# Spreading the decode rows' top-256 rounds over the prompt attention loop on the Vector engine

A Trainium2 kernel in raw Bass, reviewed for correctness before it was run.

## The reference

~~~python
import math
import jax, jax.numpy as jnp
from jax import lax
import numpy as np
D_MODEL = 1024
BATCH = 1
SEQ = 1024
DEPTH = 1
DEC_BATCH = 8
DEC_SEQ = 1
PAST_LEN = 2048
PAGE_SIZE = 128
POOL_WIDTH = D_MODEL // 2
POOL_WINDOWS = (2, 4, 8, 16)
POOL_GROUPS = 4
POOL_GROUP_DIM = POOL_WIDTH // POOL_GROUPS
POOL_BUF = 15
N_HEADS = 8
N_KV_HEADS = 4
HEAD_DIM = 64
GROUP = N_HEADS // N_KV_HEADS
ATTN_WIDTH = N_HEADS * HEAD_DIM
KV_WIDTH = N_KV_HEADS * HEAD_DIM
IDX_HEADS = 4
IDX_DIM = 64
TOPK_MAX = 256
Q_BLOCK = 128
N_BUCKETS = 32
MAX_DISTANCE = 128
D_FF = -(-(8 * D_MODEL) // (3 * 256)) * 256
EPS = 1e-6
IN_SPLITS = (POOL_WIDTH, ATTN_WIDTH, KV_WIDTH, KV_WIDTH, IDX_HEADS * IDX_DIM, IDX_DIM, IDX_HEADS, 2 * D_MODEL)
IN_WIDTH = POOL_WIDTH + ATTN_WIDTH + 2 * KV_WIDTH + IDX_HEADS * IDX_DIM + IDX_DIM + IDX_HEADS + 2 * D_MODEL
kernel_name = 'hybrid_pool_dsa_decoder_step'
def rms_norm(x, g):
    xf = x.astype(jnp.float32)
    xf = xf * lax.rsqrt(jnp.mean(xf * xf, axis=-1, keepdims=True) + EPS)
    return xf.astype(x.dtype) * g
def project_in(x, ln1, w_in):
    B, S = x.shape[:2]
    z = jnp.einsum('bsd,de->bse', rms_norm(x, ln1), w_in)
    offs = np.cumsum((0,) + IN_SPLITS)
    u, q, k, v, qi, ki, wi, gates = [z[..., offs[i]:offs[i + 1]] for i in range(len(IN_SPLITS))]
    q = q.reshape(B, S, N_HEADS, HEAD_DIM)
    k = k.reshape(B, S, N_KV_HEADS, HEAD_DIM)
    v = v.reshape(B, S, N_KV_HEADS, HEAD_DIM)
    qi = qi.reshape(B, S, IDX_HEADS, IDX_DIM)
    return u, q, k, v, qi, ki, wi, gates
def pool_mixer(u_ext, n_prev, pos0, pool_w, pool_scale):
    T = u_ext.shape[1] - n_prev
    pos = pos0 + jnp.arange(T, dtype=jnp.int32)
    outs = []
    for gi, w in enumerate(POOL_WINDOWS):
        ug = u_ext[..., gi * POOL_GROUP_DIM:(gi + 1) * POOL_GROUP_DIM].astype(jnp.float32)
        cs = jnp.cumsum(ug, axis=1)
        lagged = jnp.pad(cs, ((0, 0), (w, 0), (0, 0)))[:, :cs.shape[1]]
        win = (cs - lagged)[:, n_prev:]
        count = jnp.minimum(w, pos + 1).astype(jnp.float32)
        d = win / count[None, :, None] - ug[:, n_prev:]
        outs.append(jnp.einsum('btc,ce->bte', d.astype(u_ext.dtype), pool_w[gi]))
    return jnp.concatenate(outs, axis=-1) * pool_scale
def rel_bucket(dist):
    max_exact = N_BUCKETS // 2
    d = jnp.maximum(dist, 1).astype(jnp.float32)
    large = max_exact + (jnp.log(d / max_exact) / math.log(MAX_DISTANCE / max_exact)
                         * (N_BUCKETS - max_exact)).astype(jnp.int32)
    return jnp.where(dist < max_exact, dist, jnp.minimum(large, N_BUCKETS - 1))
def indexer_select(qi, wi, ki, q_pos, k_pos, n_top):
    s = jnp.einsum('bqhd,bld->bqhl', qi.astype(jnp.float32), ki.astype(jnp.float32)) * IDX_DIM ** -0.5
    w = wi.astype(jnp.float32) * IDX_HEADS ** -0.5
    score = jnp.einsum('bqh,bqhl->bql', w, jax.nn.relu(s))
    score = jnp.where((k_pos[None, :] <= q_pos[:, None])[None], score, -jnp.inf)
    return lax.top_k(score, n_top)[1]
def attend(q, k_sel, v_sel, sel_pos, q_pos, rel_bias):
    B, Q = q.shape[:2]
    K = sel_pos.shape[-1]
    qg = q.reshape(B, Q, N_KV_HEADS, GROUP, HEAD_DIM)
    logits = jnp.einsum('bqcgd,bqkcd->bqcgk', qg, k_sel).astype(jnp.float32) * HEAD_DIM ** -0.5
    dist = q_pos[None, :, None] - sel_pos
    bias = rel_bias[rel_bucket(jnp.maximum(dist, 0))].astype(jnp.float32)
    bias = jnp.moveaxis(bias.reshape(B, Q, K, N_KV_HEADS, GROUP), 2, -1)
    valid = (dist >= 0)[:, :, None, None, :]
    probs = jax.nn.softmax(jnp.where(valid, logits + bias, -jnp.inf), axis=-1)
    out = jnp.einsum('bqcgk,bqkcd->bqcgd', probs.astype(v_sel.dtype), v_sel)
    return out.reshape(B, Q, ATTN_WIDTH)
def prompt_sparse_attention(q, k, v, qi, ki, wi, rel_bias):
    B, S = q.shape[:2]
    n_top = min(TOPK_MAX, S // 4)
    n_blk = S // Q_BLOCK
    k_pos = jnp.arange(S, dtype=jnp.int32)
    def to_blocks(a):
        return jnp.moveaxis(a.reshape((B, n_blk, Q_BLOCK) + a.shape[2:]), 1, 0)
    def one_block(args):
        qb, qib, wib, start = args
        q_pos = start + jnp.arange(Q_BLOCK, dtype=jnp.int32)
        idx = indexer_select(qib, wib, ki, q_pos, k_pos, n_top)
        k_sel = jax.vmap(lambda kb, ib: kb[ib])(k, idx)
        v_sel = jax.vmap(lambda vb, ib: vb[ib])(v, idx)
        return attend(qb, k_sel, v_sel, idx, q_pos, rel_bias)
    starts = jnp.arange(n_blk, dtype=jnp.int32) * Q_BLOCK
    out = lax.map(one_block, (to_blocks(q), to_blocks(qi), to_blocks(wi), starts))
    return jnp.moveaxis(out, 0, 1).reshape(B, S, ATTN_WIDTH)
def sample_sparse_attention(q, k_new, v_new, qi, ki_new, wi, cache_k, cache_v, cache_idx_k, page_table, rel_bias):
    B, T = q.shape[:2]
    n_past = page_table.shape[1] * PAGE_SIZE
    L = n_past + T
    n_top = min(TOPK_MAX, L // 4)
    ki_past = cache_idx_k[page_table].reshape(B, n_past, IDX_DIM)
    ki_all = jnp.concatenate([ki_past.astype(ki_new.dtype), ki_new], axis=1)
    q_pos = n_past + jnp.arange(T, dtype=jnp.int32)
    k_pos = jnp.arange(L, dtype=jnp.int32)
    idx = indexer_select(qi, wi, ki_all, q_pos, k_pos, n_top)
    in_past = (idx < n_past)[..., None, None]
    pidx = jnp.minimum(idx, n_past - 1)
    phys = jnp.take_along_axis(page_table, (pidx // PAGE_SIZE).reshape(B, -1), axis=1).reshape(pidx.shape)
    off = pidx % PAGE_SIZE
    nidx = jnp.clip(idx - n_past, 0, T - 1)
    k_sel = jnp.where(in_past, cache_k[phys, off].astype(k_new.dtype), jax.vmap(lambda kb, ib: kb[ib])(k_new, nidx))
    v_sel = jnp.where(in_past, cache_v[phys, off].astype(v_new.dtype), jax.vmap(lambda vb, ib: vb[ib])(v_new, nidx))
    return attend(q, k_sel, v_sel, idx, q_pos, rel_bias)
def merge_ffn(x, a_pool, a_attn, gates, w_pool_proj, w_attn_proj, w_out, ln2, w_gate_up, w_down):
    g = jax.nn.sigmoid(gates.astype(jnp.float32)).astype(x.dtype)
    m = (g[..., :D_MODEL] * jnp.einsum('bsc,cd->bsd', a_pool, w_pool_proj)
         + g[..., D_MODEL:] * jnp.einsum('bsc,cd->bsd', a_attn, w_attn_proj))
    h = x + jnp.einsum('bsd,de->bse', m, w_out)
    f = jnp.einsum('bsd,df->bsf', rms_norm(h, ln2), w_gate_up)
    return h + jnp.einsum('bsf,fd->bsd', jax.nn.silu(f[..., :D_FF]) * f[..., D_FF:], w_down)
def setup_inputs(seed: int = 0) -> dict:
    key = jax.random.key(seed)
    ks = jax.random.split(key, 20)
    n_pages = PAST_LEN // PAGE_SIZE
    n_phys = (DEC_BATCH * n_pages * 5) // 4
    def nrm(k, shape, scale):
        return jax.random.normal(k, shape, jnp.float32) * scale
    perm = jax.random.permutation(ks[0], n_phys)
    page_table = perm[:DEC_BATCH * n_pages].reshape(DEC_BATCH, n_pages).astype(jnp.int32)
    return {
        'x_prompt': nrm(ks[1], (BATCH, SEQ, D_MODEL), 1.0),
        'x_sample': nrm(ks[2], (DEC_BATCH, DEC_SEQ, D_MODEL), 1.0),
        'cache_k': nrm(ks[3], (DEPTH, n_phys, PAGE_SIZE, N_KV_HEADS, HEAD_DIM), 1.0),
        'cache_v': nrm(ks[4], (DEPTH, n_phys, PAGE_SIZE, N_KV_HEADS, HEAD_DIM), 1.0),
        'cache_idx_k': nrm(ks[5], (DEPTH, n_phys, PAGE_SIZE, IDX_DIM), 1.0),
        'state_pool': nrm(ks[6], (DEPTH, DEC_BATCH, POOL_BUF, POOL_WIDTH), 1.0),
        'page_table': page_table,
        'ln1': 1.0 + nrm(ks[7], (DEPTH, D_MODEL), 0.05),
        'w_in': nrm(ks[8], (DEPTH, D_MODEL, IN_WIDTH), D_MODEL ** -0.5),
        'pool_w': nrm(ks[9], (DEPTH, POOL_GROUPS, POOL_GROUP_DIM, POOL_GROUP_DIM), POOL_GROUP_DIM ** -0.5),
        'pool_scale': 1.0 + nrm(ks[10], (DEPTH, POOL_WIDTH), 0.1),
        'w_pool_proj': nrm(ks[11], (DEPTH, POOL_WIDTH, D_MODEL), POOL_WIDTH ** -0.5),
        'w_attn_proj': nrm(ks[12], (DEPTH, ATTN_WIDTH, D_MODEL), ATTN_WIDTH ** -0.5),
        'w_out': nrm(ks[13], (DEPTH, D_MODEL, D_MODEL), D_MODEL ** -0.5),
        'ln2': 1.0 + nrm(ks[14], (DEPTH, D_MODEL), 0.05),
        'w_gate_up': nrm(ks[15], (DEPTH, D_MODEL, 2 * D_FF), D_MODEL ** -0.5),
        'w_down': nrm(ks[16], (DEPTH, D_FF, D_MODEL), D_FF ** -0.5),
        'rel_bias': nrm(ks[17], (N_BUCKETS, N_HEADS), 0.5),
        'ln_final': 1.0 + nrm(ks[18], (D_MODEL,), 0.05),
    }
def reference(x_prompt, x_sample, cache_k, cache_v, cache_idx_k, state_pool, page_table, ln1, w_in, pool_w,
              pool_scale, w_pool_proj, w_attn_proj, w_out, ln2, w_gate_up, w_down, rel_bias, ln_final):
    n_past = page_table.shape[1] * PAGE_SIZE
    hp, hs = x_prompt, x_sample
    kp, vp, kip, pp, ksm, vsm, kism, psm = [], [], [], [], [], [], [], []
    for l in range(DEPTH):
        u, q, k, v, qi, ki, wi, gates = project_in(hp, ln1[l], w_in[l])
        a_pool = pool_mixer(u, 0, 0, pool_w[l], pool_scale[l])
        a_attn = prompt_sparse_attention(q, k, v, qi, ki, wi, rel_bias)
        kp.append(k); vp.append(v); kip.append(ki); pp.append(u[:, -POOL_BUF:])
        hp = merge_ffn(hp, a_pool, a_attn, gates, w_pool_proj[l], w_attn_proj[l], w_out[l], ln2[l], w_gate_up[l], w_down[l])
        u, q, k, v, qi, ki, wi, gates = project_in(hs, ln1[l], w_in[l])
        u_ext = jnp.concatenate([state_pool[l].astype(u.dtype), u], axis=1)
        a_pool = pool_mixer(u_ext, POOL_BUF, n_past, pool_w[l], pool_scale[l])
        a_attn = sample_sparse_attention(q, k, v, qi, ki, wi, cache_k[l], cache_v[l], cache_idx_k[l], page_table, rel_bias)
        ksm.append(k); vsm.append(v); kism.append(ki); psm.append(u_ext[:, -POOL_BUF:])
        hs = merge_ffn(hs, a_pool, a_attn, gates, w_pool_proj[l], w_attn_proj[l], w_out[l], ln2[l], w_gate_up[l], w_down[l])
    y_prompt = rms_norm(hp, ln_final)
    y_sample = rms_norm(hs, ln_final)
    new_k_prompt = jnp.stack(kp)
    new_v_prompt = jnp.stack(vp)
    new_idx_k_prompt = jnp.stack(kip)
    new_pool_prompt = jnp.stack(pp)
    new_k_sample = jnp.stack(ksm)
    new_v_sample = jnp.stack(vsm)
    new_idx_k_sample = jnp.stack(kism)
    new_pool_sample = jnp.stack(psm)
    return (y_prompt, y_sample, new_k_prompt, new_v_prompt, new_idx_k_prompt, new_pool_prompt,
            new_k_sample, new_v_sample, new_idx_k_sample, new_pool_sample)
_drawn_inputs = setup_inputs
def setup_inputs(seed=0):
    import zlib
    import numpy as np
    out = dict(_drawn_inputs(seed))
    spreads = {}
    factors = {}
    for name, (base, spread) in spreads.items():
        noise = np.random.default_rng([zlib.crc32(name.encode()), seed]).standard_normal(out[name].shape)
        drawn = base * np.exp(spread * noise) if base else spread * noise
        out[name] = __import__('jax').numpy.asarray(drawn.astype(out[name].dtype))
    for name, factor in factors.items():
        out[name] = (out[name] * factor).astype(out[name].dtype)
    return out
~~~

## The kernel before

This version passed the check below.

Parts that the change does not touch are left out, as marked.

~~~python
import math
from contextlib import ExitStack
import concourse.bass as bass
from concourse import mybir
F32 = mybir.dt.float32
F32R = mybir.dt.float32r
I32 = mybir.dt.int32
ALU = mybir.AluOpType
ACT = mybir.ActivationFunctionType
AX = mybir.AxisListType
P = 128
D = 1024
SEQ = 1024
NB = 8
TOK = SEQ + NB
KD = D // P
NCH = 3
CH = TOK // NCH
PW = 512
NG = 4
POOLBUF = 15
NH, NKV, HD = 8, 4, 64
IH = 4
TOPK = 256
PAGE = 128
NPAGES = 16
PAST = NPAGES * PAGE
SR = P // NPAGES
KR = PAST // P
DFF = 2816
NF = DFF // P
EPS = 1e-6
NBLK = SEQ // P
NT = NBLK + 1
C_U, C_Q, C_K, C_QI, C_G = 0, 512, 1024, 1536, 1860
NKVC = 2 * NKV * HD
NIDX = IH * HD + HD + IH
FIRST_TOPK = TOPK // P
NEG = -1.0e30
NONCAUSAL = -2.9e38
TAKEN = -3.0e38
NBUCKETS, MAXDIST = 32, 128
RW = 384
# ... lines 44 to 47 left out
def rows(t):
    return P if t < NBLK else NB
def head_tile(h):
    g, r = divmod(h, 4)
# ... lines 52 to 60 left out
def decoder_layer(nc, x_prompt, x_sample, cache_k, cache_v, cache_idx_k, state_pool, page_table, ln1, w_in,
# ... lines 62 to 78 left out
    bias_rows = nc.dram_tensor("bias_rows", [NH, P, RW], F32).ap()
# ... lines 80 to 86 left out
    with ExitStack() as outer:
        def sb_in(ctx, name, shape, dt=F32):
            return ctx.enter_context(nc.sbuf_tensor(name, shape, dt))
        def sem_in(ctx, name):
            return ctx.enter_context(nc.semaphore(name))
        ps = outer.enter_context(nc.psum_tensor("banks", [P, 8, 512], F32))
# ... lines 93 to 103 left out
        Z = sb_in(middle, "Z", [P, KD * TOK])
        M = Z[:, :].rearrange("p (k n) -> p k n", k=KD)
        qT = sb_in(middle, "qT", [P, 4, TOK])
        with ExitStack() as ctx:
# ... lines 108 to 114 left out
            UW = 16 + TOK
            UD = sb("UD", [P, NG * UW + NG * TOK])
            U = UD[:, 0:NG * UW].rearrange("p (g n) -> p g n", g=NG)
            Dp = UD[:, NG * UW:NG * UW + NG * TOK].rearrange("p (g n) -> p g n", g=NG)
            aP = UD[:, 0:NG * TOK].rearrange("p (g n) -> p g n", g=NG)
            T = UD[:, NG * UW:NG * UW + NH * 256].rearrange("p (h n) -> p h n", h=NH)
# ... lines 121 to 123 left out
            I = sb("I", [P, 3 * TOK])
            qiT = I[:, 0:2 * TOK].rearrange("p (k n) -> p k n", k=2)
            kiT = I[:, 2 * TOK:3 * TOK]
            S = I[0:64, 0:PAST + 1]
            lens = [(i + 1) * P for i in range(NBLK)]
            offs = [sum(lens[:i]) for i in range(NBLK)]
            SC = sb("SC", [P, sum(lens)])
            scs = [SC[:, offs[i]:offs[i] + lens[i]] for i in range(NBLK)]
            ss = sb("ss", [NB, PAST + 1])
            big = sb("big", [P, 2, KD, P])
            small = sb("small", [P, 2, 4, P])
            W = sb("W", [P, 4352])
# ... lines 136 to 140 left out
            KT = W[:, 0:2048].rearrange("p (b n) -> p b n", b=4)
# ... lines 142 to 146 left out
            PT = W[:, 0:KR * 64].rearrange("p (r n) -> p r n", r=KR)
            ZI = sb("ZI", [P, 576])
            ZQ = sb("ZQ", [P, 2, 576])
# ... lines 150 to 154 left out
            stat = sb("stat", [P, 3, NT])
            top8 = sb("top8", [P, 8])
            qid = small[0:NB, 1, :, :].rearrange("p k n -> p (k n)").rearrange("p (h f d) -> p h f d", h=IH, f=2)
            zw = sb("zw", [NB, 64])
# ... lines 159 to 164 left out
            R = sb("R", [64, RW])
# ... lines 166 to 187 left out
            idx_ready = sem("idx_ready"); relu_done = sem("relu_done"); score_step = sem("score_step"); causal_done = sem("causal_done")
            top_max = sem("top_max"); top_taken = sem("top_taken"); mask_ready = sem("mask_ready")
            rowid_ready = sem("rowid_ready")
            kid_in = [sem(f"kid_in{b}") for b in range(2)]
# ... lines 192 to 212 left out
            U_ITEMS, Q_ITEMS = 4, 4
            NRND = TOPK // 8
            N_CONST_DMA = 3 + 2 * NB
            UNITS = NBLK * NH
            PTB = [-(-(i + 1) // 4) for i in range(NBLK)]
# ... lines 218 to 225 left out
            def _(sp):
# ... lines 227 to 230 left out
                for t in range(3, NT):
                    sp.wait_ge(xT_ready, 2 * (t - 3) + 2)
                    sp.dma_start(x_ring[0:rows(t), t % 3, :], xp[tile_cols(t), :] if t < NBLK else xs)\
                        .then_inc(x_in[t % 3], 16)
                sp.dma_start(st_nat, state_pool[0].rearrange("b t c -> (b t) c")).then_inc(st_in, 16)
# ... lines 236 to 268 left out
            def _(pe):
# ... lines 270 to 310 left out
                n = 0
                for i in range(FIRST_TOPK, NBLK):
                    for h in range(IH):
                        half = slice(h % 2 * HD, h % 2 * HD + HD)
# ... lines 315 to 451 left out
                def times_values(n):
                    i, h = divmod(n, NH)
                    t, f = head_tile(h)
                    wait_pt_evac(pe, pt_base(n + 1) if n + 1 < UNITS else pt_base(n) + PTB[i])
                    if h == 0 and i:
                        pe.wait_ge(o_evac, i)
# ... lines 458 to 469 left out
                logits(0)
                for n in range(UNITS):
                    if n + 1 < UNITS:
                        logits(n + 1)
                    transpose_probs(n)
                    if n:
                        times_values(n - 1)
                    if n >= NH and n % NH == 1:
                        transpose_out(n // NH - 1)
                times_values(UNITS - 1)
                transpose_out(NBLK - 1)
                pe.wait_ge(logit_done, UNITS)
                wait_pt_evac(pe, pt_base(UNITS - 1) + PTB[-1])
                pe.wait_ge(mask_ready, NBLK - FIRST_TOPK + 1)
                ss_r = ss[:, 0:PAST].rearrange("b (p r) -> b r p", r=KR)
                for rc in range(4):
                    mm(ps[0:64, rc, :], e8[:, :], ss_r[:, 4 * rc:4 * rc + 4, :], start=True, stop=True)
                mm(ps[0:64, 4, 0:1], e8[:, :], ss[:, PAST:PAST + 1], start=True, stop=True).then_inc(sm_ready, 1)
                pe.wait_ge(sm_step, 8)
                pe.wait_ge(aT_evac, NBLK)
                mm(ps[0:NB, 5, 0:64], e8p[:, :], ident[0:64, 0:64], start=True, stop=True)
                for r in range(KR):
# ... lines 492 to 494 left out
                for b in range(NB):
                    pe.wait_ge(v_in[b % 2], 16 * (b // 2 + 1))
                    for g in range(2):
                        out = ps[:, 0, (2 * b + g) * 4:(2 * b + g) * 4 + 4]
                        for r in range(KR):
                            at = r * 256 + g * P
                            mm(out, v_ring[:, b % 2, at:at + P], PT[:, r, 8 * b + 4 * g:8 * b + 4 * g + 4], start=r == 0, stop=False)
                        last = mm(out, vN[0:NB, NBLK, g * P:(g + 1) * P], pd[:, 8 * b + 4 * g:8 * b + 4 * g + 4], start=False, stop=True)
                    last.then_inc(v_used, 1)
            @block.gpsimd
            def _(pool):
# ... lines 506 to 511 left out
                gp.memset(e8t[:, :], 1.0)
                gp.memset(SC[:, 0:offs[FIRST_TOPK]], 0.0)
                gp.memset(U[:, :, 0:16], 0.0)
                gp.memset(R[:, :], 0.0)
# ... lines 516 to 528 left out
                gp.affine_select(out=e8t[:, :], in_=e8t[:, :], compare_op=ALU.is_ge, fill=0.0, base=NH - 1,
                                 pattern=[[NH, NB]], channel_multiplier=-1).then_inc(consts_made, 1)
                for i in range(FIRST_TOPK):
                    d = scs[i][:, i * P:(i + 1) * P]
                    gp.affine_select(out=d, in_=d, compare_op=ALU.is_ge, fill=NEG, base=0, pattern=[[-1, P]],
                                     channel_multiplier=1).then_inc(consts_made, 1)
# ... lines 535 to 543 left out
                for b in range(NB):
                    if b < 2:
                        if b == 0:
                            pool.wait_ge(relu_done, IH * (NBLK - FIRST_TOPK))
                            pool.wait_ge(score_step, IH * (NBLK - FIRST_TOPK))
                    else:
                        pool.wait_ge(kid_used, b - 1)
                    gp.indirect_dma_start(kid[:, b % 2, :], None, i_rows, bass.IndirectOffsetOnAxis(rowid[:, b:b + 1], 0))\
                        .then_inc(kid_in[b % 2], 16)
                    if b == 0:
                        for i in range(FIRST_TOPK, NBLK):
                            pool.wait_ge(score_step, IH * (i - FIRST_TOPK + 1))
                            d = scs[i][:, i * P:(i + 1) * P]
                            gp.affine_select(out=d, in_=d, compare_op=ALU.is_ge, fill=NONCAUSAL, base=0, pattern=[[-1, P]],
                                             channel_multiplier=1).then_inc(causal_done, 1)
                        for f in range(2):
                            gp.tensor_tensor(zw[:, f * 32:(f + 1) * 32].rearrange("b (c h) -> b c h", c=NB),
                                             ident[0:NB, 0:NB].unsqueeze(2).to_broadcast([NB, NB, IH]),
                                             wiN[0:NB, NBLK, :].unsqueeze(1).to_broadcast([NB, NB, IH]), ALU.mult).then_inc(zw_made, 1)
                def load_k(b):
                    if b >= 2:
# ... lines 565 to 619 left out
                load_v(0)
                pool.wait_ge(qk_ready, UNITS)
                for b in range(1, NB):
                    load_v(b)
            @block.scalar
            def _(act):
                A = nc.scalar.activation
# ... lines 627 to 641 left out
                def natural_out(t):
# ... lines 643 to 653 left out
                    act.wait_ge(nat_evac, t + 1)
                    dst = [a[tile_cols(t), :] for a in (nk_p, nv_p, ni_p)] if t < NBLK else [nk_s, nv_s, ni_s]
                    act.dma_start(dst[0], kst[0:r, b, 0:256]).then_inc(nat_out[b], 16)
                    act.dma_start(dst[1], vN[0:r, t, :]).then_inc(nat_out[b], 16)
# ... lines 658 to 665 left out
                n = 0
                for i in range(FIRST_TOPK, NBLK):
                    for h in range(IH):
                        act.wait_ge(idx_ready, n + 1)
# ... lines 670 to 696 left out
                for f in range(2):
                    A(ss[:, 0:PAST].rearrange("b (p r f) -> b f r p", f=2, p=P)[:, f],
                      flat(4 + 2 * f)[0:NB].rearrange("b (r p) -> b r p", p=P), ACT.Copy)
                A(ss[:, PAST:PAST + 1], ps[0:NB, 0, 0:1], ACT.Copy).then_inc(ss_ready, 1)
                act.sem_inc(uq_evac, 6)
                act.sem_inc(g_evac, 3)
# ... lines 703 to 705 left out
                    for s in range(2):
                        for c in range(NCH):
                            act.wait_ge(uq_ready, it * 6 + (3 * s + c + 1))
                            A(U[:, bass.ds(it * 2 + s, 1), 16 + c * CH:16 + (c + 1) * CH].rearrange("p a c -> p (a c)"),
                              ps[:, 3 * s + c, 0:CH], ACT.Copy).then_inc(uq_evac, 1)
                act.wait_ge(stT_ready, 1)
                A(sx[:, :, :, 0:POOLBUF], ps[:, 6, 0:480].rearrange("p (g b t) -> p g b t", g=NG, b=NB), ACT.Copy).then_inc(stT_evac, 1)
                act.wait_ge(uT_ready, 1)
                A(upo[:, :], ps[0:POOLBUF + NB, 7, :], ACT.Copy).then_inc(uT_evac, 1)
                act.wait_ge(uT_evac, 1)
                act.dma_start(new_pool_prompt[0, 0], upo[0:POOLBUF, :]).then_inc(pool_out, 16)
                act.dma_start(new_pool_sample[0, :, POOLBUF - 1, :], upo[POOLBUF:POOLBUF + NB, :]).then_inc(pool_out, 16)
                with act.Fori(0, Q_ITEMS // 2) as it:
                    for s in range(2):
                        for c in range(NCH):
                            act.wait_ge(uq_ready, it * 6 + (12 + 3 * s + c + 1))
                            A(qT[:, bass.ds(it * 2 + s, 1), c * CH:(c + 1) * CH].rearrange("p a c -> p (a c)"),
                              ps[:, 3 * s + c, 0:CH], ACT.Copy, scale=HD ** -0.5).then_inc(uq_evac, 1)
                act.wait_ge(uq_evac, 6 + 24)
                for g in range(2):
                    for f in range(2):
                        half = slice(f * HD, (f + 1) * HD)
                        last = A(ZQ[half, g, :].rearrange("p (b c) -> p b c", b=NB)[:, :, 4 * g + 2 * f:4 * g + 2 * f + 2],
                                 qT[half, 2 * g:2 * g + 2, SEQ:TOK].rearrange("p e b -> p b e"), ACT.Copy)
                last.then_inc(zq_ready, 1)
                for m in range(8 * NB):
                    act.wait_ge(KT_ready, m + 1)
                    if m >= 4:
                        act.wait_ge(KT_used, m - 3)
                    A(KT[:, m % 4, :], ps[:, m % 2, :], ACT.Copy).then_inc(KT_evac, 1)
                act.wait_ge(S_ready, 1)
                A(S[:, 0:PAST], flat(4, 4)[0:64], ACT.Copy)
                A(S[:, PAST:PAST + 1], ps[0:64, 2, 0:1], ACT.Copy).then_inc(S_evac, 1)
                for n in range(NG * NCH):
                    g, c = divmod(n, NCH)
                    act.wait_ge(ap_ready, n + 1)
                    if n == 0:
                        act.wait_ge(pooled, NG)
                    A(aP[:, g, c * CH:(c + 1) * CH], ps[:, n % 4, 0:CH], ACT.Copy, scale=pscl[:, g:g + 1]).then_inc(ap_evac, 1)
                with act.Fori(0, KD // 2) as it:
                    for s in range(2):
                        for c in range(NCH):
                            act.wait_ge(g_ready, it * 6 + (3 * s + c + 1))
                            act.wait_ge(merged, it * 6 + (3 * s + c + 1))
                            A(gbuf[:, s, c, :], ps[:, c, 0:CH], ACT.Sigmoid).then_inc(g_evac, 1)
                        for c in range(NCH):
                            act.wait_ge(p_ready, it * 6 + (3 * s + c + 1))
                            A(pbuf[:, s, c, :], ps[:, 3 + c, 0:CH], ACT.Copy).then_inc(p_evac, 1)
                act.wait_ge(merged, 6 + 24)
                for n in range(UNITS):
                    i, h = divmod(n, NH)
                    t, f = head_tile(h)
                    act.wait_ge(negmax, n + 1)
                    if h == 0 and i >= 2:
                        act.wait_ge(ri_ready, i - 1)
                    A(lg[:, n % 2, 0:lens[i]], lg[:, n % 2, 0:lens[i]], ACT.Exp, bias=mx[:, n % 2, 1:2],
                      accum_out=rs[:, i % 2, 2 * t + f:2 * t + f + 1]).then_inc(exp_done, 1)
                    for q in range(PTB[i]):
                        b = pt_base(n) + q
                        if b % 2:
                            continue
                        act.wait_ge(pt_ready, b + 1)
                        if n >= 2:
                            act.wait_ge(pv_done, n - 1)
                        w = min(4, i + 1 - 4 * q) * P
                        A(PTs[:, n % 2, q * 512:q * 512 + w], ps[:, 4, 0:w], ACT.Copy).then_inc(pt_evac_a, 1)
                    if n >= NH and n % NH == 1:
                        blk = n // NH - 1
                        act.wait_ge(aT_ready, blk + 1)
                        A(qT[:, :, tile_cols(blk)], ps[:, 7, :].rearrange("p (t n) -> p t n", t=4), ACT.Copy).then_inc(aT_evac, 1)
                act.wait_ge(aT_ready, NBLK)
                A(qT[:, :, tile_cols(NBLK - 1)], ps[:, 7, :].rearrange("p (t n) -> p t n", t=4), ACT.Copy).then_inc(aT_evac, 1)
                act.wait_ge(sm_step, 5)
                A(S[:, :], S[:, :], ACT.Exp, bias=smx[:, 1:2], accum_out=smx[:, 2:3]).then_inc(sm_exp, 1)
                act.wait_ge(sp_ready, 1)
                A(pd[:, :], ps[0:NB, 5, 0:64], ACT.Copy)
                A(PT[:, :, :].rearrange("p r n -> p (r n)"), flat(6), ACT.Copy).then_inc(sp_evac, 1)
                act.wait_ge(v_used, NB)
                for f in range(2):
                    half = slice(f * HD, (f + 1) * HD)
                    for g in range(2):
                        last = A(qT[half, 2 * g:2 * g + 2, SEQ:TOK],
                                 ps[half, 0, 0:64].rearrange("p (b g f e) -> p g f e b", b=NB, g=2, f=2)[:, g, f], ACT.Copy)
                last.then_inc(so_evac, 1)
            @block.vector
            def _(dve):
                V = nc.vector
                def scale_x(t):
                    r = rows(t)
                    dve.wait_ge(x_root, t + 1)
                    V.reciprocal(stat[0:r, 2, t:t + 1], stat[0:r, 1, t:t + 1]).then_inc(rstd_ready, 1)
                    dve.wait_ge(rstd_ready, t + 1)
                    V.tensor_scalar(x_ring[0:r, t % 3, :], x_ring[0:r, t % 3, :], stat[0:r, 2, t:t + 1], None, ALU.mult).then_inc(x_scaled, 1)
                def hT_out(t):
                    r = rows(t)
                    for b in range(2):
                        dve.wait_ge(xT_ready, 2 * t + b + 1)
                        V.tensor_tensor(hT[:, 4 * b:4 * b + 4, tile_cols(t)], ps[:, b, :].rearrange("p (k n) -> p k n", k=4)[:, :, 0:r],
                                        ln1c[:, 4 * b:4 * b + 4].unsqueeze(2).to_broadcast([P, 4, r]), ALU.mult).then_inc(hT_ready, 1)
                def naturalT_out(t):
                    r = rows(t)
                    dve.wait_ge(natT_ready, t + 1)
                    V.tensor_copy(kT[:, :, tile_cols(t)], ps[:, 2, 0:256].rearrange("p (k n) -> p k n", k=2)[:, :, 0:r])
                    V.tensor_copy(qiT[:, :, tile_cols(t)], ps[:, 2, 256:512].rearrange("p (k n) -> p k n", k=2)[:, :, 0:r])
                    V.tensor_copy(kiT[:, tile_cols(t)], ps[:, 3, 0:r]).then_inc(natT_evac, 1)
                dve.wait_ge(consts_in, 16 * N_CONST_DMA)
                dve.wait_ge(pool_fill, 1)
                V.tensor_scalar(sub_m[:, :], sub_i[:, :], SR - 1, None, ALU.bitwise_and).then_inc(row_calc, 1)
                dve.wait_ge(row_calc, 1)
                V.tensor_copy(sub_f[:, :], sub_m[:, :]).then_inc(row_calc, 1)
                dve.wait_ge(row_calc, 2)
                V.tensor_scalar(rowid[:, :], pti[:, :], float(SR), sub_f[:, :], ALU.mult, ALU.add).then_inc(rowid_ready, 1)
                scale_x(0)
                scale_x(1)
                hT_out(0)
                for t in range(NT):
                    if t + 2 < NT:
                        scale_x(t + 2)
                    if t + 1 < NT:
                        hT_out(t + 1)
                    if t >= 1:
                        naturalT_out(t - 1)
                naturalT_out(NT - 1)
                dve.wait_ge(nat_evac, NT)
                n = 0
                for i in range(FIRST_TOPK, NBLK):
                    for h in range(IH):
                        dve.wait_ge(relu_done, n + 1)
                        src, w = rl[:, n % 2, 0:lens[i]], wiN[:, i, h:h + 1]
                        if h == 0:
                            V.tensor_scalar(scs[i], src, w, None, ALU.mult).then_inc(score_step, 1)
                        else:
                            dve.wait_ge(score_step, n)
                            V.scalar_tensor_tensor(scs[i], src, w, scs[i], ALU.mult, ALU.add).then_inc(score_step, 1)
                        n += 1
                def select(k, sc, r):
                    for n in range(k * NRND, (k + 1) * NRND):
                        if n:
                            dve.wait_ge(top_taken, n)
                        V.max(top8[0:r, :], sc).then_inc(top_max, 1)
                        dve.wait_ge(top_max, n + 1)
                        V.match_replace(sc, top8[0:r, :], sc, TAKEN).then_inc(top_taken, 1)
                    dve.wait_ge(top_taken, (k + 1) * NRND)
                    V.tensor_scalar(sc, sc, TAKEN, NEG, ALU.not_equal, ALU.mult).then_inc(mask_ready, 1)
                for k, i in enumerate(range(FIRST_TOPK, NBLK)):
                    dve.wait_ge(causal_done, k + 1)
                    select(k, scs[i], P)
                dve.wait_ge(ss_ready, 1)
                select(NBLK - FIRST_TOPK, ss[:, :], NB)
                def row_max(n):
                    i = n // NH
                    dve.wait_ge(qk_ready, n + 1)
                    if n >= 2:
                        dve.wait_ge(pt_ready, pt_base(n - 1))
                    if n == 0:
                        dve.wait_ge(merged, 6 + 24)
                    V.tensor_tensor_reduce(lg[:, n % 2, 0:lens[i]], flat(2 * (n % 2))[:, 0:lens[i]], scs[i], 1.0, 3 * NEG,
                                           ALU.add, ALU.max, mx[:, n % 2, 0:1]).then_inc(logit_done, 1)
                    dve.wait_ge(logit_done, n + 1)
                    V.tensor_scalar(mx[:, n % 2, 1:2], mx[:, n % 2, 0:1], -1.0, None, ALU.mult).then_inc(negmax, 1)
                def out_block(i):
                    dve.wait_ge(pv_done, NH * (i + 1))
                    dve.wait_ge(exp_done, NH * (i + 1))
                    V.reciprocal(ri[:, :], rs[:, i % 2, :]).then_inc(ri_ready, 1)
                    dve.wait_ge(ri_ready, i + 1)
                    if i:
                        dve.wait_ge(aT_ready, i)
                    V.tensor_tensor(onat[:, :].rearrange("p (h d) -> p h d", h=NH), ps[:, 6, :].rearrange("p (h d) -> p h d", h=NH),
                                    ri[:, :].unsqueeze(2).to_broadcast([P, NH, HD]), ALU.mult).then_inc(o_evac, 1)
                row_max(0)
                for n in range(UNITS):
                    i = n // NH
                    if n + 1 < UNITS:
                        row_max(n + 1)
                    for q in range(PTB[i]):
                        b = pt_base(n) + q
                        if b % 2 == 0:
                            continue
                        dve.wait_ge(pt_ready, b + 1)
                        if n >= 2:
                            dve.wait_ge(pv_done, n - 1)
                        w = min(4, i + 1 - 4 * q) * P
                        V.tensor_copy(PTs[:, n % 2, q * 512:q * 512 + w], ps[:, 5, 0:w]).then_inc(pt_evac_v, 1)
                    if n >= NH and n % NH == 0:
                        out_block(n // NH - 1)
                out_block(NBLK - 1)
                dve.wait_ge(sm_ready, 1)
                dve.wait_ge(S_evac, 1)
                V.tensor_tensor(S[:, 0:PAST], S[:, 0:PAST], flat(0, 4)[0:64], ALU.add).then_inc(sm_step, 1)
                dve.wait_ge(bias_row, NBUCKETS)
                V.scalar_tensor_tensor(S[:, PAST:PAST + 1], S[:, PAST:PAST + 1], R[:, 255:256], ps[0:64, 4, 0:1],
                                       ALU.add, ALU.add).then_inc(sm_step, 1)
                dve.wait_ge(sm_step, 2)
                near = S[:, 0:PAST].rearrange("k (r p) -> k r p", p=P)[:, :, P - P // KR:P]
                V.tensor_tensor(near, near, R[:, P - 1:P - 1 + P].rearrange("k (p r) -> k r p", r=KR), ALU.add).then_inc(sm_step, 1)
                dve.wait_ge(sm_step, 3)
                V.tensor_reduce(smx[:, 0:1], S[:, :], AX.X, ALU.max).then_inc(sm_step, 1)
                dve.wait_ge(sm_step, 4)
                V.tensor_scalar(smx[:, 1:2], smx[:, 0:1], -1.0, None, ALU.mult).then_inc(sm_step, 1)
                dve.wait_ge(sm_exp, 1)
                V.reciprocal(smx[:, 3:4], smx[:, 2:3]).then_inc(sm_step, 1)
                dve.wait_ge(sm_step, 6)
                V.tensor_scalar(S[:, :], S[:, :], smx[:, 3:4], None, ALU.mult).then_inc(sm_step, 1)
                dve.wait_ge(sm_step, 7)
                dve.wait_ge(consts_made, 3)
                V.tensor_scalar(e8p[:, :], e8t[:, :], S[:, PAST:PAST + 1], None, ALU.mult).then_inc(sm_step, 1)
        with ExitStack() as ctx:
            def sb(name, shape, dt=F32):
                return sb_in(ctx, name, shape, dt)
            def sem(name):
                return sem_in(ctx, name)
            XH, XL = sb("XH", [P, KD, TOK], F32R), sb("XL", [P, KD, TOK], F32R)
            X_ = {"hi": XH, "lo": XL}
            raw = sb("raw", [P, 2, KD * P])
            sH, sL = sb("sH", [P, 2, KD * P], F32R), sb("sL", [P, 2, KD * P], F32R)
            S_ = {"hi": sH, "lo": sL}
            ap_w = sb("ap_w", [P, 2, 4, P])
            x_nat = sb("x_nat", [P, 2, D])
            gates = sb("gates", [P, NCH, CH])
            gated = sb("gated", [P, NCH, CH])
            x_hi = sem("x_hi"); x_split = sem("x_split"); m_hi = sem("m_hi"); m_split = sem("m_split")
            slab_in = [sem(f"slab_in{b}") for b in range(2)]; slab_hi = sem("slab_hi"); slab_split = sem("slab_split")
            apw_in = [sem(f"apw_in{b}") for b in range(2)]; xn_in = [sem(f"xn_in{b}") for b in range(2)]
            gate_ready = sem("gate2_ready"); gate_done = sem("gate_done"); proj_ready = sem("proj_ready"); gated_done = sem("gated_done"); merge_done = sem("merge_done")
            xt_ready = sem("xt_ready"); xt_done = sem("xt_done"); out_ready = sem("out_ready"); res_done = sem("res_done")
            block = ctx.enter_context(nc.Block())
            @block.sync
            def _(sp):
                def slab(i):
                    if i >= 2:
                        sp.wait_ge(slab_split, i - 1)
                    m = i % KD
                    src = w_in_t[:, :, C_G + D + m * P:C_G + D + (m + 1) * P] if i < KD else wo_t[:, :, m * P:(m + 1) * P]
                    sp.dma_start(raw[:, i % 2].rearrange("p (k n) -> p k n", k=KD), src).then_inc(slab_in[i % 2], 16)
                slab(0)
                slab(1)
                for m in range(KD):
                    if m >= 2:
                        sp.wait_ge(proj_ready, 3 * (m - 1))
                    for f in range(2):
                        for g in range(2):
                            for e in range(2):
                                sp.dma_start(ap_w[f * HD:(f + 1) * HD, m % 2, 2 * g + e, :],
                                             wap_t[f, g, :, e, m * P:(m + 1) * P]).then_inc(apw_in[m % 2], 16)
                    if m >= 2:
                        sp.wait_ge(xt_ready, m - 1)
                    sp.dma_start(x_nat[:, m % 2, :], xp[tile_cols(m), :]).then_inc(xn_in[m % 2], 16)
                    slab(m + 2)
                sp.wait_ge(xt_ready, NBLK - 1)
                sp.dma_start(x_nat[0:NB, 0, :], xs).then_inc(xn_in[0], 16)
                for i in range(KD + 2, 2 * KD):
                    slab(i)
            @block.tensor
            def _(pe):
                mm, tr = nc.tensor.matmul, nc.tensor.transpose
                def transpose_x(r, b):
                    for k in range(KD):
                        last = tr(ps[:, 6 + k // 4, k % 4 * P:k % 4 * P + r], x_nat[0:r, b, k * P:(k + 1) * P], ident[0:r, 0:r])
                    last.then_inc(xt_ready, 1)
                with pe.Fori(0, KD // 2) as it:
                    for s in range(2):
                        pe.wait_ge(slab_split, it * 2 + (s + 1))
                        for c in range(NCH):
                            if s == 0:
                                pe.wait_ge(x_split, KD * (c + 1))
                            pe.wait_ge(gate_done, it * 6 + (3 * s + c + 1))
                            product(ps[:, c, 0:CH], lambda w, k: S_[w][:, s, k * P:(k + 1) * P],
                                    lambda x, k: X_[x][:, k, chunk(c)], KD).then_inc(gate_ready, 1)
                        pe.wait_ge(apw_in[s], it * 128 + 128)
                        for c in range(NCH):
                            pe.wait_ge(gated_done, it * 6 + (3 * s + c + 1))
                            for k in range(4):
                                last = mm(ps[:, 3 + c, 0:CH], ap_w[:, s, k, :], qT[:, k, chunk(c)], start=k == 0, stop=k == 3)
                            last.then_inc(proj_ready, 1)
                        pe.wait_ge(xn_in[s], it * 16 + 16)
                        pe.wait_ge(xt_done, it * 2 + (s + 1))
                        transpose_x(P, s)
                pe.wait_ge(xn_in[0], 16 * (KD // 2 + 1))
                pe.wait_ge(xt_done, KD + 1)
                transpose_x(NB, 0)
                pe.wait_ge(gated_done, 3 + KD * NCH)
                with pe.Fori(0, KD // 2) as it:
                    for s in range(2):
                        pe.wait_ge(slab_split, it * 2 + (KD + s + 1))
                        for c in range(NCH):
                            if s == 0:
                                pe.wait_ge(m_split, KD * (c + 1))
                            pe.wait_ge(res_done, it * 6 + (3 * s + c + 1))
                            product(ps[:, 3 * s + c, 0:CH], lambda w, k: S_[w][:, s, k * P:(k + 1) * P],
                                    lambda x, k: X_[x][:, k, chunk(c)], KD).then_inc(out_ready, 1)
            @block.scalar
            def _(act):
                A = nc.scalar.activation
                order = [(c, k) for c in range(NCH) for k in range(KD)]
                def high_slab(s, count, used=None):
                    act.wait_ge(slab_in[s], count)
                    if used is not None:
                        act.wait_ge(*used)
                    A(sH[:, s, :], raw[:, s, :], ACT.Copy).then_inc(slab_hi, 1)
                act.sem_inc(gate_done, 3)
                act.sem_inc(xt_done, 1)
                high_slab(0, 16)
                for n, (c, k) in enumerate(order):
                    A(XH[:, k, chunk(c)], hT[:, k, chunk(c)], ACT.Copy).then_inc(x_hi, 1)
                    if n == KD:
                        high_slab(1, 16)
                act.wait_ge(x_split, KD * NCH)
                with act.Fori(0, KD // 2) as it:
                    for s in range(2):
                        for c in range(NCH):
                            act.wait_ge(gate_ready, it * 6 + (3 * s + c + 1))
                            act.wait_ge(gated_done, it * 6 + (3 * s + c + 1))
                            A(gates[:, c, :], ps[:, c, 0:CH], ACT.Sigmoid).then_inc(gate_done, 1)
                        high_slab(s, it * 16 + 32)
                        act.wait_ge(xt_ready, it * 2 + (s + 1))
                        A(hT[:, :, bass.ds(it * (2 * P) + s * P, P)], ps[:, 6:8, :].rearrange("p b (k n) -> p (b k) n", k=4), ACT.Copy).then_inc(xt_done, 1)
                act.wait_ge(xt_ready, NT)
                A(hT[:, :, SEQ:TOK], ps[:, 6:8, :].rearrange("p b (k n) -> p (b k) n", k=4)[:, :, 0:NB], ACT.Copy).then_inc(xt_done, 1)
                for n, (c, k) in enumerate(order):
                    act.wait_ge(merge_done, 3 + NCH * (KD - 1) + c + 1)
                    A(XH[:, k, chunk(c)], M[:, k, chunk(c)], ACT.Copy).then_inc(m_hi, 1)
# ... lines 1027 to 1054 left out
            def _(dve):
                V = nc.vector
# ... lines 1057 to 1074 left out
        with ExitStack() as ctx:
# ... lines 1076 to 1083 left out
            TMP = sb("TMP", [P, 4 * D])
# ... lines 1085 to 1101 left out
            NPAIR = NF // 2
            CPP = 2 * NCH
            YPP = KD * NCH
            block = ctx.enter_context(nc.Block())
            @block.sync
            def _(sp):
# ... lines 1108 to 1118 left out
                for t in range(NT):
                    sp.wait_ge(y_ready, t + 1)
                    dst = y_prompt[0, tile_cols(t), :] if t < NBLK else y_sample.rearrange("b s d -> (b s) d")
                    sp.dma_start(dst, yo[0:rows(t), t % 2, :]).then_inc(y_out[t % 2], 16)
                for b in range(2):
                    sp.wait_ge(y_out[b], 16 * len(range(b, NT, 2)))
            @block.tensor
            def _(pe):
# ... lines 1127 to 1132 left out
                W_ = {"hi": wH, "lo": wL}
                HN = {"hi": hnH, "lo": hnL}
                A_ = {"hi": aH, "lo": aL}
# ... lines 1136 to 1188 left out
            def _(act):
                A = nc.scalar.activation
# ... lines 1191 to 1233 left out
            def _(dve):
                V = nc.vector
# ... lines 1236 to 1269 left out
_INS = ["x_prompt", "x_sample", "cache_k", "cache_v", "cache_idx_k", "state_pool", "page_table", "ln1", "w_in", "pool_w",
        "pool_scale", "w_pool_proj", "w_attn_proj", "w_out", "ln2", "w_gate_up", "w_down", "rel_bias", "ln_final"]
_OUTS = [(1, SEQ, D), (NB, 1, D), (1, 1, SEQ, NKV, HD), (1, 1, SEQ, NKV, HD), (1, 1, SEQ, HD), (1, 1, POOLBUF, PW),
         (1, NB, 1, NKV, HD), (1, NB, 1, NKV, HD), (1, NB, 1, HD), (1, NB, POOLBUF, PW)]
def kernel(**inputs):
# ... lines 1275 to 1279 left out
    for name in _INS:
        a = _np.ascontiguousarray(inputs[name])
        arrays[f"in_{name}_dram"] = a
        args.append(nc.dram_tensor(f"in_{name}_dram", a.shape, mybir.dt.from_np(a.dtype), kind="ExternalInput").ap())
    for i, shape in enumerate(_OUTS):
        args.append(nc.dram_tensor(f"out_{i}_dram", shape, F32, kind="ExternalOutput").ap())
# ... lines 1286 to 1289 left out
~~~

## The change

The Vector engine used to run all 32 max/match_replace rounds for the decode scores `ss` before the first prompt attention unit. The change splits a round into `find` and `take`, runs the first 12 rounds up front, and issues the other 20 one half per unit while the prompt attention loop waits on other engines. The mask for `ss` is then formed after the loop, just before the last output block. Selection arithmetic and semaphore totals are meant to stay the same.

~~~diff
--- before.py
+++ after.py
@@ -837,22 +837,33 @@
                         else:
                             dve.wait_ge(score_step, n)
                             V.scalar_tensor_tensor(scs[i], src, w, scs[i], ALU.mult, ALU.add).then_inc(score_step, 1)
                         n += 1
-                def select(k, sc, r):
-                    for n in range(k * NRND, (k + 1) * NRND):
-                        if n:
-                            dve.wait_ge(top_taken, n)
-                        V.max(top8[0:r, :], sc).then_inc(top_max, 1)
-                        dve.wait_ge(top_max, n + 1)
-                        V.match_replace(sc, top8[0:r, :], sc, TAKEN).then_inc(top_taken, 1)
+                def find(n, sc, r):
+                    if n:
+                        dve.wait_ge(top_taken, n)
+                    V.max(top8[0:r, :], sc).then_inc(top_max, 1)
+                def take(n, sc, r):
+                    dve.wait_ge(top_max, n + 1)
+                    V.match_replace(sc, top8[0:r, :], sc, TAKEN).then_inc(top_taken, 1)
+                def to_mask(k, sc):
                     dve.wait_ge(top_taken, (k + 1) * NRND)
                     V.tensor_scalar(sc, sc, TAKEN, NEG, ALU.not_equal, ALU.mult).then_inc(mask_ready, 1)
                 for k, i in enumerate(range(FIRST_TOPK, NBLK)):
                     dve.wait_ge(causal_done, k + 1)
-                    select(k, scs[i], P)
+                    for n in range(k * NRND, (k + 1) * NRND):
+                        find(n, scs[i], P)
+                        take(n, scs[i], P)
+                    to_mask(k, scs[i])
+                N_PROMPT = NBLK - FIRST_TOPK
+                def sample_half_round(m):
+                    (find, take)[m % 2](N_PROMPT * NRND + m // 2, ss[:, :], NB)
+                HALVES_FIRST = 2 * NRND - (UNITS - 3 * NH)
+                FIRST_UNIT = 3 * NH - 2
                 dve.wait_ge(ss_ready, 1)
-                select(NBLK - FIRST_TOPK, ss[:, :], NB)
+                for m in range(HALVES_FIRST):
+                    sample_half_round(m)
+                dve.wait_ge(mask_ready, N_PROMPT)
                 def row_max(n):
                     i = n // NH
                     dve.wait_ge(qk_ready, n + 1)
                     if n >= 2:
@@ -876,8 +887,10 @@
                 for n in range(UNITS):
                     i = n // NH
                     if n + 1 < UNITS:
                         row_max(n + 1)
+                    if 0 <= n - FIRST_UNIT < 2 * NRND - HALVES_FIRST:
+                        sample_half_round(n - FIRST_UNIT + HALVES_FIRST)
                     for q in range(PTB[i]):
                         b = pt_base(n) + q
                         if b % 2 == 0:
                             continue
@@ -887,8 +900,9 @@
                         w = min(4, i + 1 - 4 * q) * P
                         V.tensor_copy(PTs[:, n % 2, q * 512:q * 512 + w], ps[:, 5, 0:w]).then_inc(pt_evac_v, 1)
                     if n >= NH and n % NH == 0:
                         out_block(n // NH - 1)
+                to_mask(N_PROMPT, ss[:, :])
                 out_block(NBLK - 1)
                 dve.wait_ge(sm_ready, 1)
                 dve.wait_ge(S_evac, 1)
                 V.tensor_tensor(S[:, 0:PAST], S[:, 0:PAST], flat(0, 4)[0:64], ALU.add).then_inc(sm_step, 1)
~~~

## The check

The check is the build for the chip, then a run in the instruction-level simulator with its race detector on. The run must end, and the outputs must be finite and agree with the reference within bounds. The ways it can end:

A. it passes
B. a data race: two accesses to the same memory (SBUF, PSUM or DRAM) that nothing orders, a PSUM bank conflict among them
C. a semaphore race: a wait that different increments can meet, or an increment or clear that is not ordered with a wait and can change what the wait sees
D. deadlock or hang: instructions wait on each other for ever, whether the build finds the cycle, the simulator stops, or the run times out
E. NaN or inf turns up in an output or on the way
F. wrong values: finite, but they differ from the reference by more than the check allows
G. a read of memory that was never written or still holds another tile's data, or an access out of bounds
H. the build refuses the kernel: no space, an operand or instruction that the hardware rules do not allow, or a check of the builder such as low-precision accumulation
I. the chip stops the program with an error

## The review, before the run

**Round counts.** `NRND` is 32, `UNITS` 64 and `NH` 8. `HALVES_FIRST = 2 * NRND - (UNITS - 3 * NH)` is 64 - 40 = 24, and `FIRST_UNIT` is 22.
- The up-front loop runs m = 0..23, which is rounds 192..203, each as find then take.
- The guard `0 <= n - FIRST_UNIT < 2 * NRND - HALVES_FIRST` holds for n = 22..61 and gives m = 24..63. Even m selects `find`, odd m `take`, and m // 2 runs 12..31.
- All 64 halves are issued once and in order. None falls beyond n = 63.

**top_max and top_taken.** Only the Vector engine increments them.
- The prompt part ends at 192 for both, and the sample part reaches 224.
- `find(204)` at unit 22 waits `top_taken` 204, which `take(203)` supplied. `take(n)` waits `top_max` n + 1, supplied by the preceding find.
- `to_mask(N_PROMPT, ss[:, :])` waits (6 + 1) * 32 = 224, which the take at unit 61 supplies. No value is ambiguous or out of reach.

**top8.** Prompt and sample rounds share it, but all prompt rounds finish first. Only sample halves touch it inside the loop. `row_max`, the `PTs` copy and `out_block` use `mx`, `lg`, `PTs`, `ri` and `onat`. Splitting a round therefore leaves `top8` intact between its find and its take. Each `match_replace` call names its own `top8` operand, so an unrelated Vector instruction between `find` and `take` does not disturb it.

**ss.** ACT writes it before `ss_ready`, and the Vector engine still waits for that before the first half. Each find/take pair is ordered by the two semaphores. PE reads it only after `pe.wait_ge(mask_ready, NBLK - FIRST_TOPK + 1)`, which is 7. The seventh increment is now the late `to_mask`, so PE cannot see a half-selected row. `ss` is its own SBUF tensor, not a view of `W`, `I` or `UD`, so its longer life meets no reuse inside the block.

**scs.** Moving the sample rounds removes the later `top_taken` waits that used to stand between the prompt masks and `row_max`. The new `dve.wait_ge(mask_ready, N_PROMPT)` replaces them. Six prompt masks have been issued by then and the seventh comes after the loop, so the wait of 6 has one meaning. It precedes `row_max(0)`, so every mask write is complete before `scs[i]` is read.

**Deadlock.** Inside the loop the halves wait only on earlier Vector instructions, so they delay the engine but close no cycle.
- At the tail, PE runs `transpose_out(NBLK - 1)` before its `mask_ready` wait, so it should need `out_block(7)`.
- The Vector engine issues `to_mask` first, and that depends on nothing from PE. It then issues `out_block(7)`, then waits `sm_ready`.
- PE gets its last output block, then mask 7, then signals `sm_ready`.

**PSUM.** No half touches PSUM. The bank waits (`logit_done`, `pt_ready`, `pv_done`, `pt_evac_v`) keep their counts, and each increment stays on its producing instruction. PE's overwrite of banks 0–4 with the sample mask still waits `logit_done` 64 and the PT evacuations.

**Same-engine hazards.** The Trainium skill's VectorE page says program order alone does not make a read-after-write safe on this engine. Each dependent pair here keeps an explicit wait, including mask after last take.

**Shapes, numerics, scope.** Operands stay `ss[:, :]`, [8, 2049], and `top8[0:NB, :]`, both starting at partition 0. The `TAKEN` and `NEG` constants and the number of rounds are unchanged, so the selected sets are identical. The helpers take `n` as a parameter, so the loop variables do not leak into them.

**Least trusted place.** The place is the later arrival of `mask_ready` 7. An omitted line on another engine that waits for 7 before feeding the first attention units would now hang. The one visible outside wait comes after the attention loop. The K loads, pooling and merge have no data need for the decode mask, since it enters the sample logits only through the `e8` matmuls.

Chances: A 92%, B 2.5%, C 1%, D 2.5%, E 0.3%, F 1%, G 0.3%, H 0.3%, I 0.1%.

Forecast: A

## The result

The version passed the check.

## Which parts matter

Each of these was run through the same check:

- the change without its part at lines 880 to 880 (from `for q in range(PTB[i]):`) of the kernel before: deadlocked ("DeadlockException: Deadlock detected! / simulate(): machine quiescent with 15 timeline(s) still parked — deadlock: /   core 0 I-2614: parked on SemWait { wait: SyncWait { sync_type: semaphore, id: 180, ant_name: Some("o_evac"), wait_mode: sem_ge_imm, wait_value: Some(8), wait_reg: None }, receive_overhead_ns: 12 }")

## Why

**The total the mask waits for.** The riskiest line is in `to_mask`: `dve.wait_ge(top_taken, (k + 1) * NRND)`, with k = 6 for `ss`, so 224.
- The prompt rounds bring `top_taken` to 192.
- The 24 halves up front are 12 whole rounds and bring it to 204.
- The other 40 halves run at units 22 to 61 under `if 0 <= n - FIRST_UNIT < 2 * NRND - HALVES_FIRST:`. The last is m = 63, a `take` of round 192 + 31 = 223, which makes 224.

**The run without the in-loop part decides this.** It deadlocked, and the printed wait is on `o_evac` with value 8.
- On the Vector engine, `to_mask(N_PROMPT, ss[:, :])` stands before `out_block(NBLK - 1)`. Without the 40 halves `top_taken` stops at 204, so by this count the engine is held at 224.
- `out_block` raises `o_evac` once per block. The loop calls it at n = 8, 16, ..., 56, seven times, so the eighth increment is the call after `to_mask`.
- On PE, `transpose_out(NBLK - 1)` stands before the `mask_ready` wait for 7. A wait for eight finished blocks fits it, though its body is left out above.

The printed instruction therefore waits for the Vector engine, which waits for takes that were never issued. It is a missing count rather than a circle of waits.

**Slack in the placement.** The last half falls at unit 61 and the loop ends at 63. With `FIRST_UNIT` at 24 the last half would fall at 63 and still fit. At 25 the last take would fall outside and 223 would be reached, with the same hang (not run).

**Order inside a round.** `find` writes `top8` and `take` reads it after `dve.wait_ge(top_max, n + 1)`. The next `find` waits `top_taken`, so it can neither overwrite `top8` nor read `ss` too early. A split round also needs that nothing else writes either tensor between its halves, and no printed line of the loop does. Dropping one of these waits would leave a dependency on the same engine without a semaphore (not run).

**Place of the late mask.** PE waits `pe.wait_ge(mask_ready, NBLK - FIRST_TOPK + 1)` before the matmuls that raise `sm_ready`. `to_mask` stands before `dve.wait_ge(sm_ready, 1)`. Put after that line, each engine would wait for the other (not run). The same PE wait keeps the matmuls off a half-selected `ss`.

**Prompt masks.** `dve.wait_ge(mask_ready, N_PROMPT)` waits for 6 before the first `row_max`. The seventh increment is issued only after the loop, so 6 has one meaning.

**Not settled.** No run leaves out that `mask_ready` wait. The up-front rounds still wait on takes issued after all six masks, so it may be more than the check needs. The deadlock text names one of 15 parked timelines. Nothing shows whether the change saves time.

## On a chip

The pass does not show that spreading the rounds makes the kernel faster on a chip, since no timing is shown. The Trainium skill's VectorE page warns that a same-engine read-after-write without a semaphore can read stale data. The changed lines keep a wait between each find, take and mask, so nothing shown points to a different result there.

## The review in hindsight

The deciding step was the count of halves: 24 up front, 40 at units 22 to 61, and the last take supplying 224 to `to_mask`. The run without the in-loop part bears it out: with those halves gone the kernel stops. The tail walk was also right to place `to_mask` before `out_block(7)` and before the `sm_ready` wait.

One sentence is inexact: "Moving the sample rounds removes the later `top_taken` waits that used to stand between the prompt masks and `row_max`." Twelve rounds stay in front of `row_max(0)`, and their waits up to `top_taken` 203 still stand after the prompt masks. What left that place is the remaining 20 rounds and the wait for 224. The new `mask_ready` wait makes the ordering explicit, but the review did not show that it is needed.

## What to carry to other kernels

When a serial block of work is spread over the trips of another loop, count the pieces issued before, inside and after the loop, and compare the sum with the wait that closes the work. In the run without the in-loop pieces the total fell short, and the printed wait was on `o_evac`, a different semaphore from the one with the missing increments. From a parked instruction, go back along the producing engine's code to the first wait that cannot be met.
